# A change to a kernel

A Trainium2 kernel in Tile. Each change is traced through the code before it is run; then its result is given, and at the end why.

## The inputs

From the reference program:

~~~python
D_MODEL = 1024
BATCH = 1
SEQ = 256
DEPTH = 2
GRID_W = 64
CTX_LEN = 256
N_ADA = 9
FFN_DIM = 2816
RMS_EPS = 1e-6
ROPE_THETA = 10000.0
Q_BLOCK = 128
MLA_HEADS = 8
MLA_NOPE = 64
MLA_ROPE = 32
MLA_V = 64
MLA_Q_LORA = 256
MLA_KV_LORA = 128
MLA_SCALE = (MLA_NOPE + MLA_ROPE) ** -0.5
GLA_HEADS = 4
GLA_DK = 64
GLA_DV = 128
GLA_GATE_RANK = 16
GLA_GATE_TEMP = 16.0
GLA_CHUNK = 64
GQA_HEADS = 8
GQA_KV_HEADS = 2
GQA_HEAD_DIM = 64
GQA_SCALE = GQA_HEAD_DIM ** -0.5
HY_WIDTH = 512
HY_ORDER = 2
HY_SHORT = 3
HY_BANDS = 16
HY_EMB = 2 * HY_BANDS + 1
HY_HIDDEN = 64
HY_SIN_FREQ = 1.0
HY_DECAY_TARGET = 1e-2
HY_SHORT_DECAY_PCT = 0.3
HY_LONG_DECAY_PCT = 1.5
HY_FILTER_OUT_STD = 0.01
N_BRANCH = 4
BRANCH_WIDTH = 512
P_IN = sum(IN_SIZES)
kernel_name = "hybrid_parallel_mla_gla_gqa_hyena_dit_block"
~~~

The reference program's inputs, by name, type and shape:

~~~text
x: float32 [1, 256, 1024]
c: float32 [1, 1024]
ctx: float32 [1, 256, 1024]
c_ctx: float32 [1024]
ada_w: float32 [2, 1024, 9216]
ada_b: float32 [2, 9216]
norm_g: float32 [2, 3, 1024]
ffn_w_gate: float32 [2, 2, 1024, 2816]
ffn_w_up: float32 [2, 2, 1024, 2816]
ffn_w_down: float32 [2, 2, 2816, 1024]
w_in: float32 [2, 1024, 8384]
mla_q_norm_g: float32 [2, 256]
mla_w_uq: float32 [2, 256, 768]
mla_kv_norm_g: float32 [2, 128]
mla_w_ukv: float32 [2, 128, 1024]
gla_w_gate: float32 [2, 2, 16, 256]
gla_b_gate: float32 [2, 2, 256]
gla_norm_g: float32 [2, 128]
gqa_q_norm_g: float32 [2, 64]
gqa_k_norm_g: float32 [2, 64]
hy_sconv_w: float32 [2, 3, 1536]
hy_sconv_b: float32 [2, 1536]
hy_filt_w1: float32 [2, 33, 64]
hy_filt_b1: float32 [2, 64]
hy_filt_w2: float32 [2, 64, 64]
hy_filt_b2: float32 [2, 64]
hy_filt_w3: float32 [2, 64, 2048]
hy_filt_bias: float32 [2, 2, 512]
w_branch: float32 [2, 4, 512, 1024]
w_out: float32 [2, 1024, 1024]
final_g: float32 [1024]
~~~

## The kernel

This version passes the check below. Parts that the changes do not touch are left out, as marked.

~~~python
import math
from contextlib import ExitStack
import numpy as np
import concourse.bass as bass
import concourse.tile as tile
from concourse import mybir
F32 = mybir.dt.float32
F32R = mybir.dt.float32r
I32 = mybir.dt.int32
AF = mybir.ActivationFunctionType
ALU = mybir.AluOpType
AX = mybir.AxisListType
PSUM = bass.MemoryType.PSUM
P = 128
D = 1024
KD = 8
L = 256
NT = 512
DEPTH = 2
FFN = 2816
KF = FFN // P
EPS = 1e-6
PAIRS = ((0, 2), (1, 3), (4, 5), (6, 8), (7, 9), (10, 11), (12, 14), (13, 15), (16, 17))
GROUPS = ((0, 8), (8, 16), (16, 22))
VEC = {}
_o = 0
for _n, _w in (("norm_g", DEPTH * 3 * KD), ("ada_b", DEPTH * 72), ("final_g", KD), ("q_g", DEPTH * 2),
               ("kv_g", DEPTH), ("gla_b", DEPTH * 4), ("gla_g", DEPTH), ("sw", DEPTH * 36), ("sb", DEPTH * 12),
               ("hb", DEPTH * 2)):
    VEC[_n] = (_o, _w)
    _o += _w
NVEC = _o
TAB = {}
_o = 0
for _n, _w in (("kcos", 64), ("ksin", 64), ("spec", 2)):
    TAB[_n] = (_o, _w)
    _o += _w
NTAB = _o
SIZES = (256, 128, 32, 256, 256, 512, 32, 512, 512, 128, 128, 1536, 4096)
OFF = np.concatenate([[0], np.cumsum(SIZES)])
(O_CQ, O_CKV, O_KR, O_BQ, O_BK, O_BV, O_LR, O_OG, O_GQ, O_GK, O_GV, O_DP, O_GATE, _) = [int(v) for v in OFF]
AHEAD = 200
FIRST = 2000
NF = 7
SHARE_W = 1
PHASES = {"first": {"fh": 11, "fl": 9, "hp": 8, "aw": 6, "ft": 5},
          "ffn": {"fh": 16, "fl": 10, "aw": 8},
          "mix": {"y": 8, "o": 16, "p": 11, "g": 10},
          "end": {"o": 12},
          "end1": {"mp": 9, "mg": 8, "qp": 9, "qg": 7},
          "end2": {"p": 11, "y": 4, "Yh": 4, "Yl": 4, "lv": 6, "lg": 4}}
SHARE = {"first": {"x": "v"},
         "ffn": {"x": "v"},
         "mix": {k: v for v, ks in (("v", "x hv mv lv"), ("p", "hp hH mp qp lp yh"), ("g", "hg mg qg lg yl"),
                                    ("y", "Yh Yl")) for k in ks.split()},
         "end": {"x": "v", "hv": "v", "mv": "v", "hg": "v", "hp": "p", "hH": "p", "yh": "p"}}
HEAD = 5
TM = ("ck", "vr", "cq", "gq0", "gq1", "bv0", "bv1", "og0", "og1")
MLA_SCALE = 96 ** -0.5
GQA_SCALE = 64 ** -0.5
def axial(dim):
    half = dim // 4
    freqs = (np.float32(10000.0) ** (-np.arange(half, dtype=np.float32) / np.float32(half))).astype(np.float32)
    t = np.arange(L)
    cs, sn = [], []
    for pos in (t // 64, t % 64):
        ang = pos.astype(np.float32)[:, None] * freqs[None, :]
        c, s = np.cos(ang).astype(np.float32), np.sin(ang).astype(np.float32)
        cs += [c, c]
        sn += [-s, s]
    return np.concatenate(cs, 1), np.concatenate(sn, 1)
def swap_cols(dim):
    half = dim // 4
    i = np.arange(dim)
    return np.where(i % (2 * half) < half, i + half, i - half)
def tables():
    T = {}
    tab = np.zeros((P, NTAB), np.float32)
    def put(n, a):
        o, w = TAB[n]
        tab[:, o:o + w] = a.reshape(P, w)
# ... lines 82 to 84 left out
    T["mtab"] = np.concatenate([np.tile(c.T, (4, 1)), np.tile(s.T, (4, 1))], 1)
    c, s = axial(64)
    T["gtab"] = np.stack([c, s]).reshape(2, 2, P, 64).transpose(2, 0, 1, 3).reshape(P, 256)
    sc = np.ones((P, NT), np.float32)
    sc[:64, 0::64] = 0.0
    sc[64:, 63::64] = 0.0
# ... lines 91 to 99 left out
    t = np.arange(L)
    ang = 2 * np.pi * ((t[:, None] * t[None, :]) % 512) / 512
    fre, fim = np.cos(ang), -np.sin(ang)
    ifim = fim.copy()
# ... lines 104 to 107 left out
    f = np.linspace(1e-4, 15, 16, dtype=np.float32)
    fw = w[:, None] * f[None, :]
    T["feat"] = np.concatenate([tl[:, None], np.cos(fw), -np.sin(fw)], -1).T
    dl = np.abs(np.linspace(math.log(1e-2) / 1.5, math.log(1e-2) / 0.3, 512, dtype=np.float32))
    wf = np.exp(-tl[:, None] * dl[None, :]).astype(np.float32)
    T["win"] = wf.reshape(2, P, 512)
    return T
def pack(inp):
    g = {k: np.asarray(v) for k, v in inp.items()}
    A = {}
    A["xT"] = np.concatenate([g["x"][0], g["ctx"][0]], 0).T.reshape(KD, P, NT)
    A["cc"] = np.stack([g["c"][0], g["c_ctx"]], -1).reshape(KD, P, 2).transpose(1, 0, 2)
    aw = g["ada_w"].reshape(DEPTH, KD, P, 18, 512)[:, :, :, np.array(PAIRS)]
    A["ada"] = aw.transpose(0, 3, 1, 2, 4, 5).reshape(DEPTH, 9, KD, P, 1024)
    gu = np.stack([g["ffn_w_gate"], g["ffn_w_up"]], 2)
    A["gu"] = (gu.reshape(DEPTH, 2, 2, KD, P, KF, P).transpose(0, 1, 5, 2, 4, 3, 6)
# ... lines 124 to 127 left out
    def put(n, a):
        o, w = VEC[n]
        v[:, o:o + w] = a.reshape(P, w)
# ... lines 131 to 155 left out
    def tiles(o, n, m=P):
        return (wi[..., o:o + n].reshape(DEPTH, KD, P, n // m, m).transpose(0, 3, 2, 1, 4)
                .reshape(DEPTH, n // m, P, KD * m))
# ... lines 159 to 182 left out
class Net:
    def __init__(self, ctx, tc, A, out):
        self.tc, self.nc, self.A, self.out = tc, tc.nc, A, out
        pool = lambda n, b, **k: ctx.enter_context(tc.tile_pool(name=n, bufs=b, **k))
# ... lines 187 to 202 left out
    def phase(self, name, sub=None):
        self.scopes[1].close()
        if sub is None:
            self.scopes[0].close()
            self.base = dict(self.fixed)
        self.pools = self.base if sub is None else dict(self.base)
        for k, b in PHASES[sub or name].items():
            self.pools[k] = self.scopes[sub is not None].enter_context(
                self.tc.tile_pool(name=f"{sub or name}_{k}", bufs=b, reuse_waits="tile"))
        self.lane = SHARE[name]
    def psa(self, i, name="acc"):
        return self.acc[i].tile([P, 512], F32, tag=f"acc{i}", name=name)
    def pss(self, name="S"):
        return self.sps.tile([P, 512], F32, tag="S", name=name)
    def pst(self, name="T"):
        return self.tps.tile([P, 512], F32, tag="T", name=name)
    def tl(self, kind, name, n=512, dt=F32):
        kind = self.lane.get(kind, kind)
        if kind not in self.pools:
            k = ("lr", "wlg", "scan", "mask", "F", "Bm", "STl", "STc").index(name)
            return self.up.tile([P, n], dt, tag=f"ul{k}", name=name)
        return self.pools[kind].tile([P, n], dt, tag=kind, name=name)
    def pair(self, kind, name, n=512, kind2=None):
        if n <= 256:
            x = self.tl(kind, name, 512, F32R)
            return x[:, :n], x[:, 256:256 + n]
        return self.tl(kind, name, n, F32R), self.tl(kind2 or kind, name, n, F32R)
    def packed(self, kind, name, n, count):
        q = 512 // n
        x = [self.tl(kind, name) for _ in range(count // q)]
        return [x[i // q][:, i % q * n:i % q * n + n] for i in range(count)]
    def t(self, name="t", dt=F32):
        return self.tl("t", name, 512, dt)
    def ld(self, tile, src):
        self.nc.sync.dma_start(out=tile, in_=src)
        return tile
    def first(self):
        return self.tc.high_priority(offset=AHEAD)
    def mm(self, out, l, r, start, stop):
        self.nc.tensor.matmul(out, l, r, start=start, stop=stop)
    def mm3(self, out, w, x, start, stop):
        self.mm(out, w[0], x[0], start, False)
        self.mm(out, w[0], x[1], False, False)
        self.mm(out, w[1], x[0], False, stop)
    def two(self, h, l, src, eng=None):
        self.nc.scalar.copy(h, src)
        (eng or self.nc.vector).tensor_sub(l, src, h)
    def two_scaled(self, h, l, src, sc):
        self.nc.scalar.activation(h, src, AF.Identity, scale=sc)
        self.nc.vector.scalar_tensor_tensor(out=l, in0=src, scalar=sc, in1=h, op0=ALU.mult, op1=ALU.subtract)
    def raw(self, ap, n, rows=P):
        r = self.wr.tile([P, 1024], F32, tag="wr", name="wr")
        self.nc.sync.dma_start(out=r[:rows, :n], in_=ap)
        return r
    def weights(self, ap, n, rows=P, piece=512):
        with self.tc.high_priority(offset=-self.ahead):
            return self.pieces(self.raw(ap, n, rows), n, rows, min(piece, n))
    def pieces(self, r, n, rows, piece):
        parts = []
        for o in range(0, n, piece):
            m = min(piece, n - o)
            h = self.wh.tile([P, 512], F32R, tag="wh", name="wh")
            l = self.wl.tile([P, 512], F32R, tag="wl", name="wl")
            self.piece += 1
            eng = self.nc.gpsimd if self.share and self.piece % self.share == 0 else None
            self.two(h[:rows, :m], l[:rows, :m], r[:rows, o:o + m], eng)
            parts.append((h, l))
        def at(c, m):
            h, l = parts[c // piece]
            c %= piece
            return h[:rows, c:c + m], l[:rows, c:c + m]
        return at
    def tr(self, out, src):
        p = src.shape[0]
        self.nc.tensor.transpose(out, src, self.ident[:p, :p])
    def tiny(self, name, n=16, dt=F32):
        return self.sm.tile([P, 16], dt, tag=name, name=name)[:, :n]
    def rsqrt(self, out, ss, n, scale):
        nc = self.nc
        v, vh, y, a = (self.tiny(x, n) for x in ("rs_v", "rs_vh", "rs_y", "rs_a"))
        i = self.tiny("rs_i", n, I32)
        nc.vector.tensor_scalar(out=v, in0=ss, scalar1=scale, scalar2=EPS, op0=ALU.mult, op1=ALU.add)
        nc.vector.tensor_single_scalar(i, v.bitcast(I32), 1, op=ALU.arith_shift_right)
        nc.vector.tensor_scalar(out=y.bitcast(I32), in0=i, scalar1=-1.0, scalar2=float(0x5f3759df),
                                op0=ALU.mult, op1=ALU.add)
        nc.vector.tensor_scalar_mul(vh, v, -0.5)
        for it in range(3):
            nc.vector.tensor_mul(a, y, y)
            nc.vector.tensor_mul(a, a, vh)
            nc.vector.scalar_tensor_tensor(out=out if it == 2 else y, in0=a, scalar=1.5, in1=y,
                                           op0=ALU.add, op1=ALU.mult)
    def load(self):
        nc, A, c = self.nc, self.A, self.const
        def ld(name, shape, src, dt=F32):
            t = c.tile(shape, dt, name=name)
            nc.sync.dma_start(out=t, in_=src)
            return t
        cc = ld("cc", [P, KD, 2], A["cc"])
        vec = ld("vec", [P, NVEC], A["vec"])
        self.v = {n: vec[:, o:o + w] for n, (o, w) in VEC.items()}
        self.ident = ld("ident", [P, P], A["ident"])
        tab = ld("tab", [P, NTAB], A["tab"])
        self.tab = {n: tab[:, o:o + w] for n, (o, w) in TAB.items()}
        self.ones = c.tile([P, 1], F32, name="ones")
        nc.vector.memset(self.ones, 1.0)
        cs = c.tile([P, KD, 32], F32, name="cs")
        nc.vector.memset(cs, 0.0)
        th = c.tile([P, KD, 2], F32, name="th")
        nc.scalar.activation(th, cc, AF.Tanh, scale=0.5)
        nc.vector.tensor_scalar(out=th, in0=th, scalar1=1.0, scalar2=0.5, op0=ALU.add, op1=ALU.mult)
        nc.vector.tensor_mul(cs[:, :, 0:2], th, cc)
        self.cs = cs
        self.xd = [self.dram.tile([KD, P, NT], F32, name=f"xd{l}") for l in range(DEPTH)]
        self.sp = {}
        self.hs = self.dram.tile([DEPTH, 2, 5, P, 512], F32, name="hs")
    def load_x(self, src, n=NT):
        self.x = []
        for k in range(KD):
            t = self.tl("x", "x")
            self.nc.sync.dma_start(out=t[:, :n], in_=src[k][:, :n])
            self.x.append(t)
    def ada(self, l, i):
        nc = self.nc
        if l not in self.mod:
            self.mod[l] = self.const.tile([P, 72, 2], F32, name=f"mod{l}")
        ps = self.pss("ada")
        n0, n1 = PAIRS[i]
        for k in range(KD):
            src = self.A["ada"][l, i, k]
            w = self.ld(self.tl("aw", "aw", 1024), src)
            w = [w[:, :512], w[:, 512:]]
            for e in range(2):
                r = 32 * (2 * (k % 2) + e)
                self.mm(ps[r:r + 32, :], self.cs[:, k, :], w[e], k < 2, k >= KD - 2)
        ev = self.t("adaev")
        nc.scalar.copy(ev, ps)
        T = self.pst("adaT")
        for q in range(4):
            self.tr(T[:, P * q:P * q + P], ev[:, P * q:P * q + P])
        T5 = T.rearrange("p (q e n z) -> p n q z e", q=4, e=2, n=2)
        w = 4 * (n1 - n0)
        dst = self.mod[l][:, 4 * n0:4 * n0 + 2 * w, :].rearrange("p (n q) s -> p n q s", n=2)
        bias = self.v["ada_b"][:, l * 72 + 4 * n0:l * 72 + 4 * n0 + 2 * w].rearrange("p (n q) -> p n q", n=2)
        r = self.sm.tile([P, 2, 4, 2], F32, tag="adar", name="adar")
        for e in range(2):
            nc.vector.tensor_reduce(out=r[:, e], in_=T5[:, e, :, 0:2, :], axis=AX.X, op=ALU.add)
            nc.vector.tensor_add(dst[:, e, :4, :], r[:, e], bias[:, e, :4].unsqueeze(2).to_broadcast([P, 4, 2]))
    def gain(self, l, i):
        t = self.sm.tile([P, KD, 2], F32, tag="G", name="G")
        g = self.v["norm_g"][:, (l * 3 + i) * KD:(l * 3 + i + 1) * KD]
        sc = self.mod[l][:, (3 * i + 1) * KD:(3 * i + 2) * KD, :]
        self.nc.vector.scalar_tensor_tensor(out=t, in0=sc, scalar=1.0, in1=g.unsqueeze(2).to_broadcast([P, KD, 2]),
                                            op0=ALU.add, op1=ALU.mult)
        return t, self.mod[l][:, 3 * i * KD:(3 * i + 1) * KD, :]
    def gate(self, l, i, f):
        t = self.sm.tile([P, KD, 2], F32, tag="gt", name="gt")
        self.nc.vector.tensor_scalar_mul(t, self.mod[l][:, (3 * i + 2) * KD:(3 * i + 3) * KD, :], f)
        return t
    def norm(self, G, sh, n, spill=None, split=False):
        nc = self.nc
        nt = n // P
        acc = self.t("nacc")
        st = self.pst("st")
        for k in range(KD):
            if spill is not None:
                nc.sync.dma_start(out=spill[k][:, :n], in_=self.x[k][:, :n])
            if k == 0:
                nc.scalar.activation(acc[:, :n], self.x[k][:, :n], AF.Square)
                continue
            sq = self.t("sq")
            nc.scalar.activation(sq[:, :n], self.x[k][:, :n], AF.Square)
            if k < KD - 1:
                nc.gpsimd.tensor_add(acc[:, :n], acc[:, :n], sq[:, :n])
        for src, last in ((acc, False), (sq, True)):
            for t in range(nt):
                self.mm(st[:, t:t + 1], src[:, t * P:t * P + P], self.ones, not last and t == 0, last and t == nt - 1)
        rs = self.tiny("rs", nt)
        self.rsqrt(rs, st[:, :nt], nt, 1.0 / D)
        B = self.pst("B")
        for t in range(nt):
            self.tr(B[:, t * P:t * P + P], rs[:, t:t + 1].to_broadcast([P, P]))
        if sh is None:
            for k in range(KD):
                o = self.t("fo")
                nc.vector.scalar_tensor_tensor(out=o[:, :n], in0=self.x[k][:, :n], scalar=G[:, k:k + 1],
                                               in1=B[:, :n], op0=ALU.mult, op1=ALU.mult)
                nc.sync.dma_start(out=self.out[k], in_=o[:, :n])
            return None
        u = []
        for k in range(KD):
            tmp = self.t("utmp")
            a = self.up.tile([P, 512], F32R, tag=f"uh{k}", name="uh")
            b = self.up.tile([P, 512], F32R, tag=f"ul{k}", name="ul")
            for s in range(n // L):
                c = slice(s * L, s * L + L)
                h, lo = ((a, b)[s][:, :L], (a, b)[s][:, L:]) if split else (a[:, c], b[:, c])
                nc.vector.scalar_tensor_tensor(out=tmp[:, c], in0=self.x[k][:, c], scalar=G[:, k, s:s + 1],
                                               in1=B[:, c], op0=ALU.mult, op1=ALU.mult)
                nc.scalar.activation(h, tmp[:, c], AF.Identity, bias=sh[:, k, s:s + 1], scale=1.0)
                nc.vector.scalar_tensor_tensor(out=lo, in0=tmp[:, c], scalar=sh[:, k, s:s + 1],
                                               in1=h, op0=ALU.add, op1=ALU.subtract)
            u.append((a, b))
        if not split:
            return lambda k, c0, c1: (u[k][0][:, c0:c1], u[k][1][:, c0:c1])
        def at(k, c0, c1):
            x, o = u[k][c0 // L], c0 // L * L
            return x[:, c0 - o:c1 - o], x[:, L + c0 - o:L + c1 - o]
        at.step = L
        return at
    def fm(self, p, w, u, n, m=P):
        q = min(n, getattr(u, "step", n))
        for c in range(0, n, q):
            for k in range(KD):
                self.mm3(p[:m, c:c + q], w(k * m, m), u(k, c, c + q), k == 0, k == KD - 1)
    def tm(self, ap, u, toks):
        ps = [self.psa(0, "tm") for _ in toks[::2]]
        for c in range(2):
            w = self.weights(ap[c], 1024)
            for t in toks:
                for j in range(4):
                    k = 4 * c + j
                    out = ps[t // 2][:, t % 2 * 256:t % 2 * 256 + 256]
                    self.mm3(out, u(k, t * P, t * P + P), w(j * 256, 256),
                             k == 0 and t % 2 == 0, k == KD - 1 and t % 2 == 1)
            if c == 0:
                yield
        return ps
    def ffn(self, l, f, u, n, gt, filler=()):
        nc, A = self.nc, self.A
        filler = list(filler)
        for g0, g1 in GROUPS:
            hs = []
            for j in range(g0, g1):
                ps = []
                for e in range(2):
                    w = self.weights(A["gu"][l, f, j, e], 1024)
                    p = self.psa(e, "gu")
                    self.fm(p, w, u, n)
                    ps.append(p)
                t = self.t("ft")
                nc.scalar.activation(t[:, :n], ps[0][:, :n], AF.Tanh, scale=0.5)
                nc.vector.scalar_tensor_tensor(out=t[:, :n], in0=t[:, :n], scalar=1.0, in1=ps[0][:, :n],
                                               op0=ALU.add, op1=ALU.mult)
                nc.vector.tensor_mul(t[:, :n], t[:, :n], ps[1][:, :n])
                h, lo = self.pair("fh", "hh", n, "fl")
                self.two(h[:, :n], lo[:, :n], t[:, :n])
                hs.append((h, lo))
                for _ in range(2 if j < 8 else 1):
                    if filler:
                        filler.pop(0)()
            if gt.__class__ is tuple:
                gt = self.gate(*gt)
            q = g1 - g0
            for m in range(KD):
                w = self.weights(A["dn"][l, f, m, :, g0 * P:g1 * P], q * P)
                p = self.psa(m % 2, "dn")
                for j in range(q):
                    self.mm3(p[:, :n], w(j * P, P), (hs[j][0][:, :n], hs[j][1][:, :n]),
                             j == 0, j == q - 1)
                self.resid(p, m, n, gt)
    def resid(self, p, m, n, gt):
        for s in range(n // L):
            c = slice(s * L, s * L + L)
            self.nc.vector.scalar_tensor_tensor(out=self.x[m][:, c], in0=p[:, c], scalar=gt[:, m, s:s + 1],
                                                in1=self.x[m][:, c], op0=ALU.mult, op1=ALU.add)
    def spill(self, l, key, i, n=512):
        t = self.tl("m", key)
        return t, lambda: self.nc.sync.dma_start(out=self.sp[l, key][i][:, :n], in_=t[:, :n])
    def prep(self, l, u, nq):
        nc, A = self.nc, self.A
        n = nq * P
        copies = (nc.scalar.copy, nc.vector.tensor_copy)
        for key in TM + ("bq", "bk"):
            self.sp[l, key] = self.dram.tile([2, P, 512], F32, name=f"sp_{key}{l}")
        for i, key in enumerate(TM):
            toks = range(nq if key in ("cq", "gq0", "gq1", "og0", "og1") else 4)
            if key == "og0":
                for kk, m, sc in (("bk", NT, 1.0), ("bq", n, 0.125)):
                    for c in range(2):
                        p = self.psa(0, kk)
                        self.fm(p, self.weights(A["w_" + kk][l, c], 1024), u, m)
                        x, put = self.spill(l, kk, c, m)
                        nc.scalar.activation(x[:, :m], p[:, :m], AF.Copy, scale=sc)
                        put()
                        yield
            ps = yield from self.tm(A["w_tm"][l, i], u, toks)
            for b, p in enumerate(ps):
                x, put = self.spill(l, key, b)
                if key in ("og0", "og1"):
                    nc.scalar.activation(x, p, AF.Tanh, scale=0.5)
                    nc.vector.scalar_tensor_tensor(out=x, in0=x, scalar=1.0, in1=p, op0=ALU.add, op1=ALU.mult)
                else:
                    copies[b % 2](x, p)
                put()
            yield
    def softmax(self, S, nk, scale):
        nc = self.nc
        mx, nb, rs, ri = (self.tiny(x, 1) for x in ("sx_m", "sx_b", "sx_s", "sx_r"))
        nc.vector.reduce_max(out=mx, in_=S[:, :nk], axis=AX.X)
        nc.vector.tensor_scalar_mul(nb, mx, -scale)
        p = self.t("P")
        nc.scalar.activation(p[:, :nk], S[:, :nk], AF.Exp, bias=nb, scale=scale, accum_out=rs)
        nc.vector.reciprocal(ri, rs)
        nc.vector.tensor_scalar_mul(p[:, :nk], p[:, :nk], ri)
        return p
    def attend(self, kind, heads, score, v, scale, s, dst):
# ... lines 509 to 512 left out
        for j in range(2):
            pt = [self.tl(kind, "pt") for _ in range(nkt // 2)]
            for i in range(2):
                S = self.pss("S")
                score(j, 2 * s + i, S[:, :nkt * P], slice(k0 * P, NT))
                p = self.softmax(S, nkt * P, scale)
                T = self.pst("PT")
                for kt in range(nkt):
# ... lines 521 to 526 left out
        O = self.pst("O")
# ... lines 528 to 546 left out
    def mla(self, l, nq, out):
        nc, A = self.nc, self.A
# ... lines 549 to 554 left out
        qtab = self.ld(self.tl("mp", "qtab"), A["mtab"])
        ss = self.tiny("m_ss", 8)
        if nq < 4:
            nc.vector.memset(ss, 1.0)
        for t in range(4):
            j = self.t("junk")
            if t < nq:
                nc.scalar.activation(j[:, :256], cqs[t], AF.Square, scale=1.0 / 16, accum_out=ss[:, t:t + 1])
            nc.scalar.activation(j[:, 256:384], cks[t], AF.Square, scale=1.0 / 16, accum_out=ss[:, 4 + t:5 + t])
        nc.vector.tensor_scalar_mul(ss[:, 4:8], ss[:, 4:8], 2.0)
        rs = self.tiny("m_rs", 8)
        self.rsqrt(rs, ss, 8, 1.0)
        krp = self.tl("mg", "krp")
        for t in range(4):
            if t < nq:
                nc.vector.tensor_scalar_mul(cqs[t], cqs[t], rs[:, t:t + 1])
            nc.scalar.activation(cks[t], cks[t], AF.Copy, scale=rs[:, 4 + t:5 + t])
            kr, o = part("vr", t, 128, 32), krp[:, 96 * t + 64:96 * t + 96]
            nc.gpsimd.memset(krp[:, 96 * t:96 * t + 64], 0.0)
            if t < 2:
                b = self.sm.tile([P, 64], F32, tag="krb", name="krb")
# ... lines 576 to 584 left out
        for k in (2, 3, 0, 1):
            T = self.pst("aT")
            w = n if k < 2 else NT
            for t in range(w // P):
                c = slice(t * P, t * P + P)
# ... lines 590 to 599 left out
            else:
                self.two(kb[0][0][64:96], kb[0][1][64:96], T[64:96])
                for i in (1, 2):
                    for e in range(2):
                        nc.gpsimd.tensor_copy(kb[i][e][64:96], kb[0][e][64:96])
        yield
        w = self.weights(A["w_uv"][l], 512)
# ... lines 607 to 630 left out
        for hp in range(4):
# ... lines 632 to 635 left out
            for j in range(2):
# ... lines 637 to 645 left out
                r = rot[h // 4][32 * (h % 4):32 * (h % 4) + 32]
                nc.gpsimd.tensor_copy(qh[64:96, :L], r[:, :L])
                nc.gpsimd.tensor_copy(ql[64:96, :L], r[:, L:])
                qs.append((qh, ql))
            yield
            def score(j, t, S, keys):
                c = slice(t * P, t * P + P)
                self.mm3(S, (qs[j][0][:96, c], qs[j][1][:96, c]), (ks[j][0][:96, keys], ks[j][1][:96, keys]), True, True)
# ... lines 654 to 659 left out
    def gqa(self, l, nq, out):
        nc, A = self.nc, self.A
# ... lines 662 to 672 left out
        def rope(o, src, e, t, heads):
            w = heads * 64
            o3, s3 = (x.rearrange("p (h d) -> p h d", h=heads) for x in (o, src))
            if t >= 2:
                nc.vector.tensor_mul(o3, s3, gv[:, 128 * e:128 * e + 64].unsqueeze(1).to_broadcast([P, heads, 64]))
                return
            b = self.t("rpb")
            nc.vector.tensor_mul(o3, s3, gt[:, e, 0, t].unsqueeze(1).to_broadcast([P, heads, 64]))
            self.swapmul(b[:, :w], src, gt[:, e, 1, t], heads, 16)
            nc.gpsimd.tensor_add(o, o, b[:, :w])
        def normed(x, heads):
            w = heads * 64
            sq = self.t("gsq")
            nc.scalar.activation(sq[:, :w], x, AF.Square)
            ss, rs = self.tiny("g_ss", heads), self.tiny("g_rs", heads)
            nc.vector.tensor_reduce(out=ss, in_=sq[:, :w].rearrange("p (h d) -> p h d", h=heads), axis=AX.X, op=ALU.add)
            self.rsqrt(rs, ss, heads, 1.0 / 64)
            x3 = x.rearrange("p (h d) -> p h d", h=heads)
            nc.vector.tensor_mul(x3, x3, rs.unsqueeze(2).to_broadcast([P, heads, 64]))
            return x
        gval = [self.ld(self.tl("qp", "gval"), self.sp[l, "vr"][b]) for b in range(2)]
        kr = self.tl("qg", "kr")
        for b in range(2):
            k = self.ld(self.tl("qg", "gk"), self.sp[l, "ck"][b])
            x = self.t("gkn")[:, :256]
            nc.gpsimd.tensor_copy(x.rearrange("p (t d) -> p t d", t=2),
                                  k.rearrange("p (t d) -> p t d", t=2)[:, :, :P])
            normed(x, 4)
# ... lines 701 to 703 left out
        T = self.pst("kT")
# ... lines 705 to 723 left out
        for hp in range(4):
            T = self.pst("qT")
# ... lines 726 to 733 left out
            def score(j, t, S, keys):
                c = slice(t * P, t * P + P)
                self.mm(S, qs[j][:, c], ks[kv][0][:, keys], True, False)
                self.mm(S, qs[j][:, c], ks[kv][1][:, keys], False, True)
            dst = self.pair("o", "oc", n)
# ... lines 739 to 744 left out
    def gla(self, l, nq, out):
        nc, A = self.nc, self.A
# ... lines 747 to 749 left out
        T = pst("lrT")
# ... lines 751 to 763 left out
        FB = [self.tl("lp", "F"), self.tl("lp", "Bm")]
# ... lines 765 to 769 left out
        for h in range(4):
# ... lines 771 to 781 left out
            nc.scalar.activation(a, a, AF.Exp, scale=-1.0)
            nc.scalar.activation(a, a, AF.Ln, bias=1.0)
            nc.vector.tensor_scalar(out=la, in0=pre, scalar1=b, scalar2=0.0, op0=ALU.add, op1=ALU.min)
            nc.vector.tensor_sub(la, la, a)
            bc, dk = a, la
            nc.vector.tensor_tensor_scan(out=bc[:64], data0=sc[:64], data1=la[:64], initial=0.0,
                                         op0=ALU.mult, op1=ALU.add)
            nc.vector.tensor_tensor_scan(out=bc[64:, ::-1], data0=sc[64:, ::-1], data1=la[64:, ::-1], initial=0.0,
                                         op0=ALU.mult, op1=ALU.add)
            b3 = bc.rearrange("p (c t) -> p c t", t=64)
            e1 = self.t("e1")
            eL = self.tiny("eL", 8)
            for e, last in ((0, 63), (1, 0)):
                q = slice(64 * e, 64 * e + 64)
                bl = b3[q, :, last:last + 1]
                nc.vector.tensor_sub(dk[q].rearrange("p (c t) -> p c t", t=64), b3[q], bl.to_broadcast([64, 8, 64]))
                nc.scalar.activation(eL[q], b3[q, :, last], AF.Exp, scale=1.0 / 16)
            nc.scalar.activation(dk, dk, AF.Exp, scale=-1.0 / 16)
            nc.scalar.activation(e1[:, :n], bc[:, :n], AF.Exp, scale=1.0 / 16)
            ki = bc
            nc.scalar.activation(ki[:, :n], bc[:, :n], AF.Exp, scale=-1.0 / 16)
            nc.vector.tensor_mul(qd[:, :n], qd[:, :n], e1[:, :n])
            nc.vector.tensor_mul(ki[:, :n], kd[:, :n], ki[:, :n])
            nc.vector.tensor_mul(kd, kd, dk)
            yield
            for e in range(2):
                X = pss("AT")
# ... lines 809 to 815 left out
            AT = self.tl("lg", "ATs")
            nc.gpsimd.tensor_add(AT[:, :n], FB[0][:, :n], FB[1][:, :n])
            T = pst("keT")
            for t in range(4):
# ... lines 820 to 822 left out
            U = [pss("U0"), pst("U1")]
# ... lines 824 to 827 left out
            ST = [self.tl("lp", "STl"), self.tl("lp", "STc")]
            state = lambda c: ST[c // 4][:, (c % 4) * P:(c % 4) * P + P]
            for q, order in ((slice(0, 64), (4, 5, 6, 7, 0, 1, 2, 3)), (slice(64, 128), (7, 6, 5, 4, 3, 2, 1, 0))):
                if nq == 4:
                    nc.vector.memset(state(order[0])[q], 0.0)
                for i in range(7):
# ... lines 834 to 837 left out
                    else:
                        nc.vector.scalar_tensor_tensor(out=state(d)[q], in0=state(c)[q], scalar=eL[q, c:c + 1], in1=up,
                                                       op0=ALU.mult, op1=ALU.add)
            yield
            O = pst("Og")
            for t in range(nq):
                c = slice(t * P, t * P + P)
                self.mm(O[:, c], AT[:, c], v(t, h), True, False)
                for e in range(2):
                    ch = 2 * t + e
                    self.mm(O[64 * e:64 * e + 64, c], qd[:, ch * 64:ch * 64 + 64], state(ch), False, True)
            z = self.t("z")
            z3 = z[:, :n].rearrange("p (t d) -> p t d", d=P)
            nc.scalar.activation(z[:, :n], O[:, :n], AF.Square)
            ss, rs = self.tiny("l_ss", nq), self.tiny("l_rs", nq)
            nc.vector.tensor_reduce(out=ss, in_=z3, axis=AX.X, op=ALU.add)
            self.rsqrt(rs, ss, nq, 1.0 / P)
            for t in range(nq):
                c = slice(t * P, t * P + P)
                nc.vector.scalar_tensor_tensor(out=z[:, c], in0=O[:, c], scalar=rs[:, t:t + 1],
                                               in1=sg(t, h), op0=ALU.mult, op1=ALU.mult)
            T = pst("obT")
            for t in range(nq):
# ... lines 861 to 865 left out
    def dft(self, n):
        f = []
        for i in range(n):
            r = self.raw(self.A["dft"][i], 512)
            h, l = self.tl("hp", "dfth", 512, F32R), self.tl("hp", "dftl", 512, F32R)
            self.two(h, l, r[:, :512])
            f.append((h, l))
        return f
    def ft(self, name):
        return self.tl("ft", name) if self.early else self.t(name)
    def fps(self, i, name):
        return self.psa(i, name) if self.early else (self.pss, self.pst)[i](name)
    def sin(self, out, ps, b):
        nc = self.nc
        a, k = self.ft("sa"), self.ft("sk")
        A, K = a[:64, :L], k[:64, :L]
        nc.vector.tensor_scalar(out=A, in0=ps, scalar1=b, scalar2=None, op0=ALU.add)
        nc.vector.tensor_scalar(out=K, in0=A, scalar1=float(0.5 / math.pi), scalar2=12582912.0, op0=ALU.mult, op1=ALU.add)
        nc.vector.tensor_scalar(out=K, in0=K, scalar1=-12582912.0, scalar2=None, op0=ALU.add)
        for c in (6.28125, 0.0019350051879882812, 3.0199159819567e-07):
            nc.vector.scalar_tensor_tensor(out=A, in0=K, scalar=-c, in1=A, op0=ALU.mult, op1=ALU.add)
        nc.vector.tensor_scalar(out=A, in0=A, scalar1=3.1415925, scalar2=-3.1415925, op0=ALU.min, op1=ALU.max)
        nc.scalar.activation(out, A, AF.Sin)
    def filters(self):
        nc, A = self.nc, self.A
        F = self.dft(2)
# ... lines 892 to 895 left out
        for l in range(DEPTH):
# ... lines 897 to 908 left out
            for od in range(2):
# ... lines 910 to 913 left out
                for t in range(2):
# ... lines 915 to 924 left out
                    d = self.ft("hdif")
                    nc.gpsimd.tensor_sub(d, f[0], f[1])
                    nc.gpsimd.tensor_add(f[0], f[0], f[1])
                    r = []
                    for x in (f[0], d):
# ... lines 930 to 935 left out
                for m in range(2):
                    for e in range(2):
# ... lines 938 to 941 left out
                        x = self.ft("spx")
                        nc.scalar.activation(x, p, AF.Copy, scale=sp[:, m:m + 1])
                        if m == 0 and e == 1:
                            nc.gpsimd.memset(x[0:1], 0.0)
                        nc.sync.dma_start(out=self.hs[l, od, 2 * m + e], in_=x)
                        if m == 0 and e == 0:
# ... lines 948 to 956 left out
    def hyena(self, l, u, nseq, out):
        nc, A = self.nc, self.A
        n = nseq * L
        def conv(i, z):
            p = self.psa(1, "dp")
            self.fm(p, self.weights(A["w_dp"][l, i], 1024), u, n)
            w = [self.v["sw"][:, l * 36 + j * 12 + i:l * 36 + j * 12 + i + 1] for j in range(3)]
            nc.scalar.activation(z[:, :n], p[:, :n], AF.Identity, scale=w[1],
                                 bias=self.v["sb"][:, l * 12 + i:l * 12 + i + 1])
            z3, p3 = (x[:, :n].rearrange("p (s t) -> p s t", t=L) for x in (z, p))
            nc.vector.scalar_tensor_tensor(out=z3[:, :, 1:], in0=p3[:, :, :L - 1], scalar=w[0], in1=z3[:, :, 1:],
                                           op0=ALU.mult, op1=ALU.add)
            nc.vector.scalar_tensor_tensor(out=z3[:, :, :L - 1], in0=p3[:, :, 1:], scalar=w[2], in1=z3[:, :, :L - 1],
                                           op0=ALU.mult, op1=ALU.add)
        src = self.packed("hv", "hv", n, 4)
        for i in range(4):
            conv(8 + i, src[i])
            yield
        F = self.dft(3)
        for od in range(2):
            zt = []
            for t in range(2 * nseq):
                T = self.pst("zT")
                for c in range(4):
                    self.tr(T[:, c * P:c * P + P], src[c][:, t * P:t * P + P])
                h, lo = self.tl("o", "zth", 512, F32R), self.tl("o", "ztl", 512, F32R)
                self.two(h, lo, T)
                zt.append((h, lo))
            yield
            H = [self.ld(self.tl("hH", "H"), self.hs[l, od, i]) for i in range(5)]
# ... lines 987 to 995 left out
            for s in range(nseq):
                Y = []
                for m in range(2):
# ... lines 999 to 1009 left out
                    nc.vector.tensor_mul(d, pz[1], H[4] if m == 0 else H[2])
                    nc.gpsimd.tensor_sub(a, a, b)
                    nc.gpsimd.tensor_add(c, c, d)
                    for x in (a, c):
                        Y.append(self.pair("Yh", "Y", 512, "Yl"))
# ... lines 1015 to 1032 left out
        out.extend(dst)
    def merge(self, l, b, ob, u, n, first=False, last=None):
        nc, A = self.nc, self.A
        if first:
            self.y = self.packed("y", "y", n, KD)
        for mp in range(4):
            wb = self.weights(A["w_br"][l, b, mp], 1024)
            for e in range(2):
# ... lines 1041 to 1043 left out
                t = self.tl("m", "mt")
                if n == NT:
                    nc.scalar.activation(t[:, :n], pg[:, :n], AF.Tanh, scale=0.5)
                    p = self.psa(1, "br")
                else:
                    p = pg[:, n:]
                for k in range(4):
                    self.mm3(p[:, :n], wb(e * 512 + k * P, P), (ob[k][0][:, :n], ob[k][1][:, :n]), k == 0, k == 3)
                if n < NT:
                    nc.scalar.activation(t[:, :n], pg[:, :n], AF.Tanh, scale=0.5)
                y = self.y[m]
                nc.vector.scalar_tensor_tensor(out=y if first else t[:, :n], in0=t[:, :n], scalar=1.0, in1=p[:, :n],
                                               op0=ALU.add, op1=ALU.mult)
                if not first:
                    nc.vector.tensor_add(y, y, t[:, :n])
                if last is not None:
                    h, lo = self.pair("yh", "yh", n, "yl")
                    self.two(h[:, :n], lo[:, :n], y)
                    last.append((h, lo))
                yield
    def weave(self, chains, fill):
        chains = list(chains)
        more = True
        while chains or more:
            for c in list(chains):
                with self.first():
                    self.ahead = AHEAD
                    if next(c, 0) is not None:
                        chains.remove(c)
                    self.ahead = 0
            more = next(fill, 0) is None
    def mixer(self, l, u, last):
        nseq = 1 if last else 2
        self.phase("end" if last else "mix")
        nq, n = 2 * nseq, nseq * L
        oa, ob, oc, od, y = [], [], [], [], []
        if last:
            self.phase("end", "end1")
            self.share = SHARE_W
            prep = self.prep(l, u, nq)
            for _ in range(2 * HEAD):
                next(prep)
            self.weave([self.mla(l, nq, oa), self.gqa(l, nq, oc)], prep)
            self.phase("end", "end2")
            def merges():
                yield from self.merge(l, 0, oa, u, n, first=True)
                yield from self.merge(l, 2, oc, u, n)
            self.weave([self.hyena(l, u, nseq, od), self.gla(l, nq, ob)], merges())
            for _ in self.merge(l, 3, od, u, n):
                pass
            self.share = 0
        else:
            self.weave([self.hyena(l, u, nseq, od)], self.prep(l, u, nq))
            self.weave([self.mla(l, nq, oa)], self.merge(l, 3, od, u, n, first=True))
            self.weave([self.gqa(l, nq, oc)], self.merge(l, 0, oa, u, n))
            self.weave([self.gla(l, nq, ob)], self.merge(l, 2, oc, u, n))
        for _ in self.merge(l, 1, ob, u, n, last=y):
            pass
        self.load_x(self.xd[l], n)
        gt = self.gate(l, 1, 0.5)
        for m in range(KD):
            w = self.weights(self.A["w_out"][l, m], 1024)
            p = self.psa(m % 2, "wo")
            self.fm(p, w, lambda k, c0, c1: (y[k][0][:, c0:c1], y[k][1][:, c0:c1]), n)
            self.resid(p, m, n, gt)
    def run(self):
        self.load()
        self.phase("first")
        f = self.filters()
        self.early = True
        next(f)
        with self.tc.high_priority(offset=FIRST):
            self.ada(0, 0)
            self.load_x(self.A["xT"])
            self.ada(0, 1)
            u = self.norm(*self.gain(0, 0), NT)
        for _ in range(NF):
            next(f, 0)
        self.early = False
        for l in range(DEPTH):
            last = l == DEPTH - 1
            n = L if last else NT
            self.ada(l, 2)
            later = lambda l, *p: [(lambda i=i: self.ada(l, i)) for i in p]
            fill = []
            if l == 0:
                fill = [lambda: next(f, 0)] * (11 - NF)
            self.ffn(l, 0, u, NT, (l, 0, 0.25), fill + later(l, 3, 4, 6, 7))
            u = self.norm(*self.gain(l, 1), NT, self.xd[l], last)
            self.ada(l, 5)
            self.mixer(l, u, last)
            self.phase("ffn")
            u = self.norm(*self.gain(l, 2), n)
            self.ada(l, 8)
            self.ffn(l, 1, u, n, (l, 2, 0.25), [] if last else later(l + 1, 0, 1))
            if not last:
                u = self.norm(*self.gain(l + 1, 0), NT)
        self.norm(self.v["final_g"], None, L)
def emit(tc, A, out):
    with ExitStack() as ctx:
        Net(ctx, tc, A, out).run()
def kernel(**inputs):
    import concourse.bacc as bacc
    from concourse.bass_utils import run_bass_kernel_spmd
    arrays = pack(inputs)
    nc = bacc.Bacc("TRN2", target_bir_lowering=False, num_devices=1)
    A = {n: nc.dram_tensor(f"in_{n}", a.shape, mybir.dt.from_np(a.dtype), kind="ExternalInput").ap()
         for n, a in arrays.items()}
    out = nc.dram_tensor("out_y", (KD, P, L), F32, kind="ExternalOutput").ap()
    with tile.TileContext(nc, ) as tc:
        emit(tc, A, out)
    r = run_bass_kernel_spmd(nc, [{f"in_{n}": a for n, a in arrays.items()}], core_ids=[0])
    y = r.results[0]["out_y"]
    return np.ascontiguousarray(y.reshape(D, L).T)[None]
~~~

## The check

Each version is built for the chip and then run in the instruction-level simulator with its race detector on. The run must end, and the outputs must be finite and agree with the reference within bounds. A version can fail by a data race, a semaphore race, a deadlock, NaN or inf, wrong values, a read of memory that it has not written, or a refusal by the build. The simulator fills memory that was never written with NaN and refuses most reads of bytes that still belong to an earlier tile. Tile gives a tile its slot at its first write; tiles of one tag take their slots in the order in which the code first writes them, while other ready work may be reordered; a deadlock over slots is found when the kernel is built.

## Change 1, to the kernel above

~~~diff
--- before.py
+++ after.py
@@ -40,8 +40,7 @@
 OFF = np.concatenate([[0], np.cumsum(SIZES)])
 (O_CQ, O_CKV, O_KR, O_BQ, O_BK, O_BV, O_LR, O_OG, O_GQ, O_GK, O_GV, O_DP, O_GATE, _) = [int(v) for v in OFF]
 AHEAD = 200
-FIRST = 2000
-NF = 7
+NF = 8
 SHARE_W = 1
 PHASES = {"first": {"fh": 11, "fl": 9, "hp": 8, "aw": 6, "ft": 5},
           "ffn": {"fh": 16, "fl": 10, "aw": 8},
@@ -279,18 +278,19 @@
         return self.sm.tile([P, 16], dt, tag=name, name=name)[:, :n]
     def rsqrt(self, out, ss, n, scale):
         nc = self.nc
-        v, vh, y, a = (self.tiny(x, n) for x in ("rs_v", "rs_vh", "rs_y", "rs_a"))
-        i = self.tiny("rs_i", n, I32)
+        v, y, a, z = (self.tiny(x, n) for x in ("rs_v", "rs_y", "rs_a", "rs_z"))
+        c = 0.703952253
         nc.vector.tensor_scalar(out=v, in0=ss, scalar1=scale, scalar2=EPS, op0=ALU.mult, op1=ALU.add)
-        nc.vector.tensor_single_scalar(i, v.bitcast(I32), 1, op=ALU.arith_shift_right)
-        nc.vector.tensor_scalar(out=y.bitcast(I32), in0=i, scalar1=-1.0, scalar2=float(0x5f3759df),
+        nc.vector.tensor_scalar(out=y.bitcast(I32), in0=v.bitcast(I32), scalar1=-0.5, scalar2=float(0x5f1ffff9),
                                 op0=ALU.mult, op1=ALU.add)
-        nc.vector.tensor_scalar_mul(vh, v, -0.5)
-        for it in range(3):
-            nc.vector.tensor_mul(a, y, y)
-            nc.vector.tensor_mul(a, a, vh)
-            nc.vector.scalar_tensor_tensor(out=out if it == 2 else y, in0=a, scalar=1.5, in1=y,
-                                           op0=ALU.add, op1=ALU.mult)
+        nc.vector.tensor_mul(a, y, y)
+        nc.vector.tensor_mul(a, a, v)
+        nc.vector.scalar_tensor_tensor(out=y, in0=a, scalar=-2.38924456, in1=y, op0=ALU.add, op1=ALU.mult)
+        nc.vector.tensor_mul(a, y, y)
+        nc.vector.tensor_scalar_mul(z, y, -0.375 * c)
+        nc.vector.scalar_tensor_tensor(out=a, in0=a, scalar=c * c, in1=v, op0=ALU.mult, op1=ALU.mult)
+        nc.vector.scalar_tensor_tensor(out=a, in0=a, scalar=-10.0 / 3.0, in1=a, op0=ALU.add, op1=ALU.mult)
+        nc.vector.scalar_tensor_tensor(out=out, in0=a, scalar=5.0, in1=z, op0=ALU.add, op1=ALU.mult)
     def load(self):
         nc, A, c = self.nc, self.A, self.const
         def ld(name, shape, src, dt=F32):
@@ -358,7 +358,7 @@
         t = self.sm.tile([P, KD, 2], F32, tag="gt", name="gt")
         self.nc.vector.tensor_scalar_mul(t, self.mod[l][:, (3 * i + 2) * KD:(3 * i + 3) * KD, :], f)
         return t
-    def norm(self, G, sh, n, spill=None, split=False):
+    def stats(self, n, spill=None):
         nc = self.nc
         nt = n // P
         acc = self.t("nacc")
@@ -381,6 +381,10 @@
         B = self.pst("B")
         for t in range(nt):
             self.tr(B[:, t * P:t * P + P], rs[:, t:t + 1].to_broadcast([P, P]))
+        return B
+    def norm(self, G, sh, n, spill=None, split=False, B=None):
+        nc = self.nc
+        B = B or self.stats(n, spill)
         if sh is None:
             for k in range(KD):
                 o = self.t("fo")
@@ -390,17 +394,20 @@
             return None
         u = []
         for k in range(KD):
-            tmp = self.t("utmp")
+            xb, y = self.t("xb"), self.t("uy")
+            nc.vector.tensor_mul(xb[:, :n], self.x[k][:, :n], B[:, :n])
             a = self.up.tile([P, 512], F32R, tag=f"uh{k}", name="uh")
             b = self.up.tile([P, 512], F32R, tag=f"ul{k}", name="ul")
             for s in range(n // L):
                 c = slice(s * L, s * L + L)
                 h, lo = ((a, b)[s][:, :L], (a, b)[s][:, L:]) if split else (a[:, c], b[:, c])
-                nc.vector.scalar_tensor_tensor(out=tmp[:, c], in0=self.x[k][:, c], scalar=G[:, k, s:s + 1],
-                                               in1=B[:, c], op0=ALU.mult, op1=ALU.mult)
-                nc.scalar.activation(h, tmp[:, c], AF.Identity, bias=sh[:, k, s:s + 1], scale=1.0)
-                nc.vector.scalar_tensor_tensor(out=lo, in0=tmp[:, c], scalar=sh[:, k, s:s + 1],
-                                               in1=h, op0=ALU.add, op1=ALU.subtract)
+                nc.scalar.activation(h, xb[:, c], AF.Identity, bias=sh[:, k, s:s + 1], scale=G[:, k, s:s + 1])
+                nc.gpsimd.tensor_scalar(out=y[:, c], in0=xb[:, c], scalar1=G[:, k, s:s + 1],
+                                        scalar2=sh[:, k, s:s + 1], op0=ALU.mult, op1=ALU.add)
+                if split:
+                    nc.vector.tensor_sub(lo, y[:, c], h)
+            if not split:
+                nc.vector.tensor_sub(b[:, :n], y[:, :n], a[:, :n])
             u.append((a, b))
         if not split:
             return lambda k, c0, c1: (u[k][0][:, c0:c1], u[k][1][:, c0:c1])
@@ -1112,11 +1119,11 @@
         f = self.filters()
         self.early = True
         next(f)
-        with self.tc.high_priority(offset=FIRST):
-            self.ada(0, 0)
-            self.load_x(self.A["xT"])
-            self.ada(0, 1)
-            u = self.norm(*self.gain(0, 0), NT)
+        self.load_x(self.A["xT"])
+        self.ada(0, 0)
+        B = self.stats(NT)
+        self.ada(0, 1)
+        u = self.norm(*self.gain(0, 0), NT, B=B)
         for _ in range(NF):
             next(f, 0)
         self.early = False
@@ -1127,6 +1134,7 @@
             later = lambda l, *p: [(lambda i=i: self.ada(l, i)) for i in p]
             fill = []
             if l == 0:
+                f = self.filters()
                 fill = [lambda: next(f, 0)] * (11 - NF)
             self.ffn(l, 0, u, NT, (l, 0, 0.25), fill + later(l, 3, 4, 6, 7))
             u = self.norm(*self.gain(l, 1), NT, self.xd[l], last)
~~~

### Trace

1. Hunks in order.
- Constants: `FIRST` is removed and `NF` goes from 7 to 8.
- `rsqrt`: new arithmetic on `sm` tags rs_v, rs_y, rs_a, rs_z. Tags rs_vh and rs_i are gone.
- `norm` is split: `stats` returns the PSUM tile `B` (tag "T", pool `tps`), and `norm` takes `B=`.
- `norm` loop: `xb` and `y` from tag "t", ScalarE writes `h`, GpSimd writes `y`, VectorE writes `lo` or `b`.
- `run` start: no priority block; order is `load_x`, `ada(0, 0)`, `stats`, `ada(0, 1)`, `gain`, `norm`.
- `run` loop: for `l == 0`, `f = self.filters()` is bound anew before `fill`.

2. `rsqrt` seed. `in0=v.bitcast(I32), scalar1=-0.5, scalar2=float(0x5f1ffff9)`. The Trainium skill (VectorE: DVE Perf Modes) states that integer operands are converted to fp32 and are exact only below 2^24. For v = 1.0 the bits are 0x3f800000 = 1065353216. Half is 0x1fc00000, and 0x5f1ffff9 − 0x1fc00000 = 0x3f5ffff9, about 0.875. Values near 1.6e9 round to steps of 128, a relative seed error near 1e-5, small against the seed's own error.

3. `rsqrt` iterations, v = 1. a = 0.875² · 1 = 0.765625. y = (a − 2.38924456) · 0.875 = −1.420667, so c·y = −1.000082: y now holds −r/c with r ≈ 1/sqrt(v). z = y · (−0.375c) = 0.375r, positive. a = y² · c² · v = r²v = t = 1.000164. The next line gives (t − 10/3)·t, and out = (t² − 10t/3 + 5) · 0.375r = r(15/8 − 5t/4 + 3t²/8). With t = 1 + d this is r(1 − d/2 + 3d²/8), the series of r·t^(−1/2) to second order. For d near 1e-3 the residual is about 5d³/16, below fp32 rounding. Signs and constants agree. Each of `v`, `y`, `a`, `z` is written before it is read. `ss` is read only by the first line, so the PSUM operand `st[:, :nt]` remains a single PSUM input.

4. `B = B or self.stats(n, spill)`. With `B=None` it calls `stats`, passing `spill`, so `self.xd[l]` is still written. The first call passes a tile, and `or` takes its truth value. The tile class is not printed and the Trainium skill does not say how it answers. This point stays open and carries no verdict.

5. Slots of tag "T" at the start. Write order: adaT of `ada(0, 0)`, `st`, `B`, adaT of `ada(0, 1)`. Does `B` block the second adaT? `B` is released after the eight `tensor_mul(xb, self.x[k], B)`. `gain(0, 0)` reads `mod` columns 8:16 and the shift 0:8. `PAIRS[0] = (0, 2)` writes 0:4 and 8:12; `PAIRS[1] = (1, 3)` writes 4:8 and 12:16. So `G` needs the second adaT. `xb` is released only after `h` and `y`, which need `G`. With one "T" slot and fewer than eight free "t" slots this would be a cycle. With two slots, `st` is released by the first line of `rsqrt` before `B` is written, and the second adaT takes that slot. The printed `U = [pss("U0"), pst("U1")]` does not settle the count, and the pool sizes are in `__init__`, left out. Tag "t" order: adaev of `ada(0, 1)` comes before the first `xb`, so no `xb` holds the slot that adaev needs. No printed line forces a deadlock here.

6. `norm` operands. `tensor_mul(xb, x, B)` has one SBUF and one PSUM input, legal on VectorE. The activation takes `scale` and `bias` as [128, 1] pointers `G[:, k, s:s + 1]` and `sh[:, k, s:s + 1]`, both fp32. `gpsimd.tensor_scalar` reads `xb`, `G` (`sm`) and `sh` (`mod`, `const`) and writes `y`, all SBUF, so GpSimd touches no PSUM. The previous GpSimd write to `y` covers other columns (`c` = 0:256, then 256:512) on the same partitions.

7. `norm` values. n = 512, not split: s = 0, 1 fill `a[:, 0:256]`, `a[:, 256:512]` and all of `y`, then `b = y − a` over 512 columns. n = 256: s = 0 only, and every slice is `:n`. Split: s = 0 gives h = `a[:, :256]`, lo = `a[:, 256:]`; s = 1 gives the same in `b`. In each case h + lo = y = x·B·G + sh, the same quantity as before. Two "t" tiles are live per k; `stats` already holds `acc` and `sq` together, so two slots exist.

8. The generator count. Before the change: one `next(f)`, `NF` = 7 more, then `11 - NF` = 4 in `fill`, 12 calls on a single generator. After: 1 + 8 = 9 calls on the first generator. Then `f = self.filters()` rebinds `f`, and the lambdas `next(f, 0)` look `f` up when called, so the `11 - 8` = 3 filler calls go to a fresh generator. The first generator is dropped after 9 steps. The fresh one starts at `F = self.dft(2)` and `for l in range(DEPTH)` with l = 0, and gets 3 steps.

9. What the steps write. `filters` loops l, then od, and writes `self.hs[l, od, 2 * m + e]` at the end of each od body, so (l = 1, od = 1) is written last. The `yield` lines are left out. The passing constants budget 12 calls, and 9 leave three of them undone. Had 9 been enough, the last three would be empty calls; even the old split ran calls 9 to 12 as fillers, which fits 12 calls for two layers, about 6 each. On that count 9 steps finish layer 0 and stop inside layer 1. The three fresh steps reach no further than layer 0 and rewrite the same values at most. No other printed line writes `self.hs`.

10. Do the fresh steps build? They run inside `ffn(0, 0, …)`, still in phase "first", where pool "hp" has 8 slots. `dft(2)` takes 4 tiles; the first generator's 4 have no later readers traced and are released after their last one. `self.early` is False, so `ft` and `fps` use "t", "S" and "T", as the old fillers did. `fill` holds 3 + 4 = 7 entries, popped two per j for j = 0 to 3, so `ada(0, 3)`, 4, 6, 7 all run. No shortage follows from the printed lines.

11. The read. In `mixer(1, u, True)`, `hyena` runs `H = [self.ld(self.tl("hH", "H"), self.hs[l, od, i]) for i in range(5)]` for l = 1, od = 0 and 1. At least `hs[1, 1, :]` has no writer in the program. `hs` is a DRAM tile named once in `load`, with no earlier contents. The DMA reads bytes never written. If the read is let through, the NaN fill enters `tensor_mul(d, pz[1], H[...])`, then `od`, `merge(l, 3, …)`, `y`, `resid` and the output.

12. Weighing. The `rsqrt` and `norm` rewrites hold up arithmetically. The open points in steps 4 and 5 would surface at build but rest on unprinted lines. The restarted generator is a fault on every schedule, given the 12-call count: part of layer 1's filter spectra, at least `hs[1, 1, :]`, stays unwritten. The first event is the load of `self.hs[1, od, i]`, a read of memory never written; NaN in the computation follows it. The forecast is a failure at that read, with NaN as the next most likely form.

Verdict before the run: it reads memory that it has not written, or goes out of bounds (chance of passing: 5 in 100).

### Result

The version produced NaN or inf.

~~~text
NonfiniteError: hs_114 has 65536 nan elements, 100%
~~~

## Trying a fix

Step 9 finds this fault. The message's hs_114 is the DRAM tile `self.hs`; 65536 elements equal one 128 × 512 plane, all NaN, hence never written before the load of step 11. Continuing the first generator supplies its missing steps; `NF = 8` can stay.

~~~diff
--- before.py
+++ after.py
@@ -1135,5 +1135,4 @@
             fill = []
             if l == 0:
-                f = self.filters()
                 fill = [lambda: next(f, 0)] * (11 - NF)
             self.ffn(l, 0, u, NT, (l, 0, 0.25), fill + later(l, 3, 4, 6, 7))
~~~

The three fillers again advance the generator that already took nine steps, giving twelve in all, so every plane of `hs` should be written before `hyena` loads it. The build already accepted the new `norm` and its slots. Remaining risks are a different slot order once the later filter steps return, and values from the new `rsqrt` and `norm`, which the NaN could have hidden; the arithmetic of steps 3 and 7 supports those values. Chance of passing: 91 in 100.

The patched version passed the check.

The patched version passed in the simulator; it was not run on a chip. The run confirms that continuing the one generator cures the fault, and that `NF = 8` can stay with 1 + 8 + 3 = 12 calls. Only the rebinding is given up. How steps divide between layers rests on left-out `yield` lines. The new `rsqrt` and `norm` passed together, so neither is proven alone.

## Why change 1 failed

The deciding rule comes from the code: every `hs` slice that `hyena` loads needs an earlier write, so of the twelve `next` calls one generator must take enough to reach the last of these writes. One object protected this before, with 1 + 7 + 4 calls. On a chip the load would bring in whatever those DRAM bytes held, and `tensor_mul(d, pz[1], H[4] if m == 0 else H[2])` would carry such values towards the output.

The trace in hindsight. Steps 8, 9 and 11 decided it. Step 12 expected a stop for unwritten memory and ranked NaN second; the run reported NaN in `hs` itself, where step 11 had allowed it to travel on to the output. The verdict thus named the wrong kind of failure.

Step 9 rested on left-out `yield` lines and guessed about 6 steps per layer; the message does not give the index of the slice. The doubts of steps 4 and 5 are settled for this check: the version was built and run. The patched version keeps `B or self.stats(n, spill)` and the new `rsqrt` and `norm`, which supports steps 2, 3, 6 and 7 in the simulator.

To carry over. Where a generator is advanced from several places through a captured name, count the `next` calls per generator object after any change that rebinds the name or shifts the split. Then check that every buffer slice that is read is still written before its reader.
